# A change to a kernel

A Trainium2 kernel in Tile for eight cores. Each change is traced through the code before it is run; then its result is given, and at the end why.

## The inputs

From the reference program:

~~~python
D_MODEL = 1024
BATCH = 1
SEQ = 1024
DEPTH = 1
D_MIX = D_MODEL
D_POOL = D_MIX // 2
D_LRU = D_MIX - D_POOL
POOL_WINDOWS = (2, 4, 8, 16)
N_POOL_GROUPS = len(POOL_WINDOWS)
POOL_GROUP_WIDTH = D_POOL // N_POOL_GROUPS
LRU_HEADS = 8
LRU_BLOCK = D_LRU // LRU_HEADS
CONV_WIDTH = 4
LRU_C = 8.0
D_FF = 4 * D_MODEL
PLE_DIM = 256
RMS_EPS = 1e-6
D_IN_PROJ = D_POOL + D_LRU + D_LRU
kernel_name = "hybrid_pool_rglru_block"
_drawn_inputs = setup_float32
def setup_float32(seed: int = 0) -> dict:
    key = jax.random.key(0)
    ks = jax.random.split(key, 24)
    f32 = jnp.float32
    nrm = lambda k, shape, scale: jax.random.normal(k, shape, f32) * scale
    gain = lambda k, shape: 1.0 + 0.05 * jax.random.normal(k, shape, f32)
    L = DEPTH
    rad = jnp.sqrt(jax.random.uniform(ks[12], (L, D_LRU), f32, 0.9 ** 2, 0.999 ** 2))
    lru_L = jnp.log(rad) - jnp.log1p(-rad)
    return {
        "x": jax.random.normal(ks[0], (BATCH, SEQ, D_MODEL), f32),
        "p": jax.random.normal(ks[1], (DEPTH, BATCH, SEQ, PLE_DIM), f32),
        "norm_mix_g": gain(ks[2], (L, D_MODEL)),
        "w_in": nrm(ks[3], (L, D_MODEL, D_IN_PROJ), D_MODEL ** -0.5),
        "pool_w": nrm(ks[4], (L, N_POOL_GROUPS, POOL_GROUP_WIDTH, POOL_GROUP_WIDTH), POOL_GROUP_WIDTH ** -0.5),
        "pool_b": nrm(ks[5], (L, N_POOL_GROUPS, POOL_GROUP_WIDTH), 0.01),
        "pool_scale": gain(ks[6], (L, D_POOL)),
        "conv_w": nrm(ks[7], (L, CONV_WIDTH, D_LRU), CONV_WIDTH ** -0.5),
        "conv_b": nrm(ks[8], (L, D_LRU), 0.01),
        "gate_a_w": nrm(ks[9], (L, LRU_HEADS, LRU_BLOCK, LRU_BLOCK), LRU_BLOCK ** -0.5),
        "gate_a_b": nrm(ks[10], (L, LRU_HEADS, LRU_BLOCK), 0.01),
        "gate_x_w": nrm(ks[11], (L, LRU_HEADS, LRU_BLOCK, LRU_BLOCK), LRU_BLOCK ** -0.5),
        "gate_x_b": nrm(ks[13], (L, LRU_HEADS, LRU_BLOCK), 0.01),
        "lru_L": lru_L,
        "w_out": nrm(ks[14], (L, D_MIX, D_MODEL), D_MIX ** -0.5),
        "norm_mlp_g": gain(ks[15], (L, D_MODEL)),
        "w_up": nrm(ks[16], (L, D_MODEL, D_FF), D_MODEL ** -0.5),
        "w_down": nrm(ks[17], (L, D_FF, D_MODEL), D_FF ** -0.5),
        "norm_ple_g": gain(ks[18], (L, D_MODEL)),
        "w_ple_gate": nrm(ks[19], (L, D_MODEL, D_MODEL), D_MODEL ** -0.5),
        "b_ple_gate": nrm(ks[20], (L, D_MODEL), 0.01),
        "w_ple_proj": nrm(ks[21], (L, PLE_DIM, D_MODEL), PLE_DIM ** -0.5),
        "norm_final_g": gain(ks[22], (D_MODEL,)),
    }
def setup_float32(seed=0):
    import zlib
    import numpy as np
    out = dict(_drawn_inputs(seed))
    spreads = {}
    factors = {'pool_b': 8.0,
     'conv_b': 6.399,
     'gate_a_b': 64.0,
     'gate_x_b': 64.0,
     'norm_ple_g': 23.814,
     'b_ple_gate': 200.0}
    for name, (base, spread) in spreads.items():
        noise = np.random.default_rng([zlib.crc32(name.encode()), seed]).standard_normal(out[name].shape)
        drawn = base * np.exp(spread * noise) if base else spread * noise
        out[name] = __import__('jax').numpy.asarray(drawn.astype(out[name].dtype))
    for name, factor in factors.items():
        out[name] = (out[name] * factor).astype(out[name].dtype)
    return out
def setup_inputs():
    return {k: jnp.asarray(v).astype(jnp.bfloat16) for k, v in setup_float32(0).items()}
~~~

## The kernel

This version passes the check below.

~~~python
import contextlib
import numpy as np
import ml_dtypes
from concourse import mybir, bass
from concourse.libnrt import get_dma_mask_from_physical, logical_to_physical_core_id
ALL = ("core_a", "core_b", "hbm")
GRP = ("core_a", "core_b")
GR = [list(range(8))]
AF = mybir.ActivationFunctionType
OP = mybir.AluOpType
F32 = mybir.dt.float32
BF = mybir.dt.bfloat16
POOL_E = mybir.EngineType.Pool
EPS = 1e-6
def input_shard_spec():
    return {
        "p": (None, None, ALL, None),
        "w_up": (None, None, "hbm"),
        "w_down": (None, "hbm", None),
    }
def pool_tables():
    t = np.arange(-16, 128)[:, None]
    j = np.arange(128)[None, :]
    tabs = np.zeros((8, 144, 4, 128), np.float32)
    for r in range(8):
        for g, w in enumerate((2, 4, 8, 16)):
            band = ((j - t >= 0) & (j - t < w)).astype(np.float32)
            cnt = np.minimum(j + 1, w) if r == 0 else w
            tabs[r, :, g, :] = band / cnt - (j == t)
    tabs = np.concatenate([tabs[:, 16:], tabs[:, :16]], axis=1)
    return tabs.astype(ml_dtypes.bfloat16)
def rank_flags():
    f = np.zeros((8, 128, 16), np.float32)
    for r in range(8):
        if r:
            f[r, :, r - 1] = 1.0
        f[r, :, 8] = r == 0
        f[r, :, 9] = r != 0
    return f
def rank_core(arm, r):
    ph = logical_to_physical_core_id(arm.logical - arm.logical % 8 + r, arm.node_id_4) % 128
    return ph % 8, get_dma_mask_from_physical(int(arm) % 128, ph)
def kernel(tc, ins, outs):
    nc = tc.nc
    V, S, P, T, SY = nc.vector, nc.scalar, nc.gpsimd, nc.tensor, nc.sync
    out = outs[0]
    ENG = mybir.EngineType
    x = ins["x"][0]
    w_in = ins["w_in"][0].rearrange("(k p) c -> p k c", p=128)
    w_out = ins["w_out"][0]
    tabs = nc.inline_tensor(pool_tables(), name="pool_tabs")
    flags = nc.inline_tensor(rank_flags(), name="rank_flags")
    with (
        tc.sbuf_pool(name="cst", bufs=1) as cst,
        tc.psum_pool(name="ps", bufs=4) as ps,
        tc.psum_pool(name="pacc", bufs=4) as pacc,
    ):
        def C(shape, dt, name):
            return cst.tile(shape, dt, name=name)
        frs = contextlib.ExitStack()
        fr = frs.enter_context(tc.sbuf_pool(name="fr", bufs=1))
        wk = frs.enter_context(tc.sbuf_pool(name="wkf", bufs=2))
        def F(shape, dt, name):
            return fr.tile(shape, dt, name=name)
        xo = C([128, 1024], BF, "xo")
        xh = F([16, 1024], BF, "xh")
        pid = S.partition_id()
        prv = S.snap((pid + 7) % 8)
        S.dma_start(out=xo[:], in_=x[bass.ds(pid * 128, 128), :])
        S.dma_start(out=xh[:], in_=x[bass.ds(prv * 128 + 112, 16), :])
        flg = C([128, 16], F32, "flg")
        S.dma_start(out=flg[:], in_=flags[bass.ds(pid, 1)].rearrange("o p j -> (o p) j"))
        tab = F([128, 4, 128], BF, "tab")
        tabh = F([16, 4, 128], BF, "tabh")
        S.dma_start(out=tab[:], in_=tabs[bass.ds(pid, 1), 0:128].rearrange("o p g j -> (o p) g j"))
        S.dma_start(out=tabh[:], in_=tabs[bass.ds(pid, 1), 128:144].rearrange("o p g j -> (o p) g j"))
        v1 = C([128, 128], BF, "v1")
        V.memset(v1[:], 0.0)
        wz = C([128, 512], BF, "wz")
        V.memset(wz[:], 0.0)
        gaw = F([128, 2, 4, 128], BF, "gaw")
        V.memset(gaw[:], 0.0)
        v2 = C([128, 128], BF, "v2")
        V.memset(v2[:], 0.0)
        ones = C([1, 128], BF, "ones")
        V.memset(ones[:], 1.0)
        ident = C([128, 128], BF, "ident")
        P.memset(ident[:], 0.0)
        P.affine_select(out=ident[:], in_=ident[:], compare_op=OP.not_equal, fill=1.0, base=0,
                        pattern=[[-1, 128]], channel_multiplier=1)
        mhalf = C([128, 2], F32, "mhalf")
        P.memset(mhalf[:], -0.5)
        phalf = C([128, 1], F32, "phalf")
        P.memset(phalf[:], 0.5)
        ssq = C([128, 4], F32, "ssq")
        V.memset(ssq[:], 1.0)
        af = [F([128, 256], F32, f"af{h}") for h in range(2)]
        for h in range(2):
            V.memset(af[h][:], 0.0)
        brow = F([1, 3, 512], BF, "brow")
        P.dma_start(out=brow[:, 0, :], in_=ins["conv_b"][:])
        P.dma_start(out=brow[:, 1, :], in_=ins["gate_a_b"].rearrange("o h c -> o (h c)"))
        P.dma_start(out=brow[:, 2, :], in_=ins["gate_x_b"].rearrange("o h c -> o (h c)"))
        for g, nm in ((0, "gate_a_w"), (1, "gate_x_w")):
            gw = ins[nm][0].rearrange("(c e) i j -> e i c j", e=2)
            for e in range(2):
                P.dma_start(out=gaw[64 * e:64 * e + 64, g, :, 64 * e:64 * e + 64], in_=gw[e])
        wi = C([128, 8, 1536], BF, "wi")
        def load_wi(c0, c1):
            SY.dma_start(out=wi[:, :, c0:c1], in_=w_in[:, :, c0:c1])
        rows = lambda ap: ap.rearrange("o (k c) -> (o k) c", c=128)
        SY.dma_start(out=v1[0:8, :], in_=rows(ins["norm_mix_g"][:]))
        SY.dma_start(out=v1[24:28, :], in_=rows(ins["lru_L"][:]))
        SY.dma_start(out=v1[8:24, :], in_=ins["conv_w"][0].rearrange("j (k c) -> (j k) c", c=128))
        load_wi(512, 768)
        load_wi(768, 1024)
        load_wi(1024, 1536)
        load_wi(0, 512)
        pw = F([128, 4, 128], BF, "pw")
        SY.dma_start(out=pw[:], in_=ins["pool_w"][0].rearrange("g i o -> i g o"))
        pbrow = F([1, 512], BF, "pbrow")
        SY.dma_start(out=pbrow[:], in_=ins["pool_b"].rearrange("o g c -> o (g c)"))
        SY.dma_start(out=v2[16:20, :], in_=rows(ins["pool_scale"][:]))
        SY.dma_start(out=v2[0:8, :], in_=rows(ins["norm_mlp_g"][:]))
        SY.dma_start(out=v2[8:16, :], in_=rows(ins["norm_ple_g"][:]))
        wo = C([128, 8, 1024], BF, "wo")
        wod = w_out.rearrange("(k p) c -> p k c", p=128)
        SY.dma_start(out=wo[:, 0:4, :], in_=wod[:, 0:4, :])
        SY.dma_start(out=wo[:, 4:6, :], in_=wod[:, 4:6, :])
        gat = C([128, 8, 8], F32, "gat")
        zP = C([128, 8, 128], BF, "zP")
        rcv = C([128, 1024], BF, "rcv")
        gout = wi[:, :, 512:1536]
        up = C([128, 8, 2048], BF, "up")
        wu = ins["w_up"][0].rearrange("(k p) c -> p k c", p=128)
        dn = C([128, 16, 1024], BF, "dn")
        wd = ins["w_down"][0].rearrange("(k p) c -> p k c", p=128)
        pg = C([128, 8, 1024], BF, "pg")
        wg = ins["w_ple_gate"][0].rearrange("(k p) c -> p k c", p=128)
        pp = C([128, 2, 1024], BF, "pp")
        pown = C([128, 256], BF, "pown")
        bg = C([128, 1024], BF, "bg")
        gf = C([128, 1024], BF, "gf")
        def load_up(q):
            SY.dma_start(out=up[:, :, 512 * q:512 * q + 512], in_=wu[:, :, 512 * q:512 * q + 512])
        def rms(ss, name, p=-0.5):
            ms = cst.tile([128, 1], F32, name=name + "_ms")
            V.tensor_scalar(ms[:], ss, 1.0 / 1024, EPS, OP.mult, OP.add)
            r = cst.tile([128, 1], F32, name=name)
            V.reciprocal(r[:], ms[:])
            return ms, r
        with tc.collective(replica_groups=GR, sems=7,
                           shared_outs=[gat[:], zP[:], rcv[:], gout]) as cc:
            s_c, s_z, s_r, s_g, s_g2, s_g3, s_g4 = cc.sems
            mfr = tc.manual_schedule(engines={ENG.Activation, ENG.PE, ENG.DVE})
            mfr.__enter__()
            def warm(n):
                wps = pacc.tile([128, 512], F32, name="acc")
                for _ in range(n):
                    T.matmul(wps[:], lhsT=wz[:, 0:128], rhs=wz[:], start=True, stop=True)
            def bc(ap, n):
                return ap.rearrange("p (k o) -> p k o", o=1).broadcast_to([128, ap.shape[1], n])
            def v3(ap):
                return ap.rearrange("p (c t) -> p c t", t=128)
            warm(8)
            vps = ps.tile([128, 128], BF, name="tp")
            T.transpose(vps[:], v1[:], ident[:])
            vT = C([128, 28], F32, "vT")
            V.tensor_copy(vT[:], vps[:, 0:28])
            warm(7)
            cwd = F([128, 4, 4, 128], BF, "cwd")
            def cw(eng, j, c):
                col = vT[:, 8 + 4 * j + c:9 + 4 * j + c]
                if eng is S:
                    S.activation(cwd[:, j, c, :], ident[:], AF.Copy, scale=col)
                else:
                    eng.tensor_scalar(cwd[:, j, c, :], ident[:], col, None, OP.mult)
            lt = C([128, 32], F32, "lt")
            Lp = vT[:, 24:28]
            V.tensor_scalar(lt[:, 0:4], Lp, -1.0, None, OP.mult)
            V.tensor_tensor(lt[:, 4:8], Lp, lt[:, 0:4], OP.max)
            V.tensor_scalar(lt[:, 16:20], Lp, 0.0, None, OP.min)
            junk = F([128, 1024], BF, "junk")
            S.activation(junk[:, 512:1024], xo[:, 512:1024], AF.Square, accum_out=ssq[:, 1:2])
            V.scalar_tensor_tensor(junk[:, 0:512], xo[:, 0:512], 1.0, xo[:, 0:512], OP.mult, OP.mult, accum_out=ssq[:, 0:1])
            junkh = F([16, 1024], BF, "junkh")
            S.activation(junkh[:, 512:1024], xh[:, 512:1024], AF.Square, accum_out=ssq[0:16, 3:4])
            V.scalar_tensor_tensor(junkh[:, 0:512], xh[:, 0:512], 1.0, xh[:, 0:512], OP.mult, OP.mult, accum_out=ssq[0:16, 2:3])
            ms0 = C([128, 2], F32, "ms0")
            V.tensor_reduce(ms0[:], ssq[:].rearrange("p (a b) -> p a b", b=2), mybir.AxisListType.X, OP.add)
            V.tensor_scalar(ms0[:], ms0[:], 1.0 / 1024, EPS, OP.mult, OP.add)
            rs0 = C([128, 2], F32, "rs0")
            P.tensor_tensor(rs0[:], ms0[:], mhalf[:], OP.pow)
            for c in range(2):
                cw(V, 0, c)
                cw(V, 1, c)
            dg = F([128, 128], BF, "dg")
            V.tensor_scalar(dg[:], ident[:], rs0[:, 0:1], None, OP.mult)
            dgh = F([16, 16], BF, "dgh")
            V.tensor_scalar(dgh[:], ident[0:16, 0:16], rs0[0:16, 1:2], flg[0:16, 9:10], OP.mult, OP.mult)
            for c in range(2):
                cw(S, 2, c)
                cw(S, 3, c)
            for j in range(4):
                cw(P, j, 3)
            zT = F([128, 8, 144], BF, "zT")
            for k0, n in ((0, 3), (3, 3), (6, 2)):
                zp = ps.tile([128, 3, 144], F32, name="tp")
                for i in range(n):
                    k = k0 + i
                    T.matmul(zp[:, i, 16:144], lhsT=xo[:, 128 * k:128 * k + 128], rhs=dg[:], start=True, stop=True)
                    T.matmul(zp[:, i, 0:16], lhsT=xh[:, 128 * k:128 * k + 128], rhs=dgh[:], start=True, stop=True)
                if k0 == 3:
                    for i in range(n):
                        S.activation(zT[:, 3 + i, :], zp[:, i, :], AF.Copy, scale=vT[:, 3 + i:4 + i])
                else:
                    V.tensor_tensor(zT[:, k0:k0 + n, :], zp[:, 0:n, :], bc(vT[:, k0:k0 + n], 144), OP.mult)
            for j in range(4):
                cw(V, j, 2)
            U = F([128, 4, 131], BF, "U")
            def lproj(h):
                pr = pacc.tile([128, 2, 131], F32, name="acc")
                for c in range(2):
                    c0 = 512 + 128 * (2 * h + c)
                    for k in range(8):
                        T.matmul(pr[:, c, :], lhsT=wi[:, k, c0:c0 + 128], rhs=zT[:, k, 13:144], start=k == 0, stop=k == 7)
                V.tensor_copy(U[:, 2 * h:2 * h + 2, :], pr[:])
            xb = [F([128, 256], BF, f"xb{h}") for h in range(2)]
            def conv(h):
                xp = pacc.tile([128, 2, 128], F32, name="acc")
                for c in range(2):
                    cc_ = 2 * h + c
                    T.matmul(xp[:, c, :], lhsT=brow[:, 0, 128 * cc_:128 * cc_ + 128], rhs=ones[:], start=True, stop=False)
                    for j in range(4):
                        T.matmul(xp[:, c, :], lhsT=cwd[:, j, cc_, :], rhs=U[:, cc_, j:j + 128], start=False, stop=j == 3)
                S.copy(v3(xb[h][:]), xp[:])
            def gate_mm(h):
                ri = pacc.tile([128, 2, 2, 128], F32, name="acc")
                for g in range(2):
                    for c in range(2):
                        cc_ = 2 * h + c
                        T.matmul(ri[:, g, c, :], lhsT=brow[:, 1 + g, 128 * cc_:128 * cc_ + 128], rhs=ones[:], start=True, stop=False)
                        T.matmul(ri[:, g, c, :], lhsT=gaw[:, g, cc_, :], rhs=v3(xb[h][:])[:, c, :], start=False, stop=True)
                return ri
            def H(name):
                return [F([128, 256], F32, f"{name}{h}") for h in range(2)]
            la, aa, nt, ix, m2, mu, hl, cA = [H(n) for n in ("la", "aa", "nt", "ix", "m2", "mu", "hl", "cA")]
            a2, bb = m2, ix
            tt = [F([128, 2, 256], F32, f"tt{h}") for h in range(2)]
            ls4 = lt[:, 28:32]
            def tanh_a(h, ri):
                S.activation(tt[h][:], ri[:].rearrange("p g c t -> p g (c t)"), AF.Tanh, scale=0.5)
            def la_(h):
                V.scalar_tensor_tensor(v3(la[h][:]), v3(tt[h][:, 0, :]), 1.0, bc(ls4[:, 2 * h:2 * h + 2], 128), OP.add, OP.mult)
            def expo(h):
                S.activation(aa[h][:], la[h][:], AF.Exp)
                S.activation(nt[h][:], la[h][:], AF.Tanh, scale=-1.0)
            def ix_(h):
                V.scalar_tensor_tensor(ix[h][:], tt[h][:, 1, :], 1.0, xb[h][:], OP.add, OP.mult)
            def m_(h):
                V.tensor_copy(v3(af[h][:])[:, :, 0:1], v3(aa[h][:])[:, :, 0:1])
                V.tensor_tensor(a2[h][:], aa[h][:], aa[h][:], OP.mult)
                V.memset(v3(aa[h][:])[:, :, 0:1], 0.0)
                V.scalar_tensor_tensor(m2[h][:], a2[h][:], 1.0, nt[h][:], OP.add, OP.mult)
                mf = v3(m2[h][:])[:, :, 0:1]
                V.tensor_scalar(mf, mf, flg[:, 9:10], flg[:, 8:9], OP.mult, OP.add)
            st = C([128, 8], F32, "st")
            def cA_(h):
                V.tensor_tensor_scan(cA[h][:], aa[h][:], af[h][:], 0.0, OP.mult, OP.add)
                V.tensor_scalar(st[:, 2 * h:2 * h + 2].rearrange("p (c o) -> p c o", o=1), v3(cA[h][:])[:, :, 127:128], flg[:, 9:10], None, OP.mult)
            def hl_(h):
                V.tensor_tensor(bb[h][:], mu[h][:], ix[h][:], OP.mult)
                V.tensor_tensor_scan(hl[h][:], aa[h][:], bb[h][:], 0.0, OP.mult, OP.add)
                V.tensor_copy(st[:, 4 + 2 * h:6 + 2 * h].rearrange("p (c o) -> p c o", o=1), v3(hl[h][:])[:, :, 127:128])
            lproj(0)
            S.activation(lt[:, 8:12], lt[:, 4:8], AF.Exp, scale=-1.0)
            S.activation(lt[:, 12:16], lt[:, 8:12], AF.Ln, bias=1.0)
            S.activation(lt[:, 24:28], lt[:, 12:16], AF.Tanh)
            P.tensor_tensor(lt[:, 20:24], lt[:, 16:20], lt[:, 12:16], OP.subtract)
            P.tensor_scalar(ls4, lt[:, 20:24], 4.0, None, OP.mult)
            lproj(1)
            conv(0)
            conv(1)
            ri0 = gate_mm(0)
            ri1 = gate_mm(1)
            tanh_a(0, ri0)
            la_(0)
            expo(0)
            ix_(0)
            tanh_a(1, ri1)
            la_(1)
            m_(0)
            expo(1)
            ix_(1)
            Gp = ps.tile([128, 4, 128], F32, name="tp")
            for c in range(4):
                for k in range(8):
                    T.matmul(Gp[:, c, :], lhsT=wi[:, k, 1024 + 128 * c:1152 + 128 * c], rhs=zT[:, k, 16:144], start=k == 0, stop=k == 7)
            G = F([128, 512], F32, "G")
            m_(1)
            V.tensor_copy(v3(G[:]), Gp[:])
            cA_(0)
            cA_(1)
            g2 = F([128, 512], F32, "g2")
            P.tensor_tensor(g2[:], G[:], G[:], OP.mult)
            P.tensor_scalar(g2[:], g2[:], 0.7978845608028654 * 0.044715, 0.7978845608028654, OP.mult, OP.add)
            P.tensor_tensor(g2[:], g2[:], G[:], OP.mult)
            for h in range(2):
                S.activation(mu[h][:], m2[h][:], AF.Sqrt, scale=0.25)
            hl_(0)
            hl_(1)
            with tc.manual_schedule(engines={POOL_E}):
                inc = cc.remote_dma_broadcast_einops(gat[:], st[:], remote_sem=s_c, repeat="R p c -> S p R c")
                P.memset(wo[0:1, 6, 0:1], 0.0)
                for q in range(2):
                    P.memset(up[0:1, 0, 512 * q:512 * q + 1], 0.0)
            SY.dma_start(out=wo[:, 6:8, :], in_=wod[:, 6:8, :])
            for q in range(2):
                load_up(q)
            v2ps = ps.tile([128, 128], BF, name="tp")
            T.transpose(v2ps[:], v2[:], ident[:])
            v2T = C([128, 20], F32, "v2T")
            u_ps = ps.tile([128, 512], F32, name="tp")
            for k in range(8):
                T.matmul(u_ps[:], lhsT=zT[:, k, 16:144], rhs=wi[:, k, 0:512], start=k == 0, stop=k == 7)
            u_sb = F([128, 512], BF, "u_sb")
            S.copy(u_sb[:], u_ps[:])
            uh_ps = ps.tile([16, 512], F32, name="tp")
            for k in range(8):
                T.matmul(uh_ps[:], lhsT=zT[:, k, 0:16], rhs=wi[:, k, 0:512], start=k == 0, stop=k == 7)
            uh_sb = F([16, 512], BF, "uh_sb")
            S.copy(v2T[:], v2ps[:, 0:20])
            S.copy(uh_sb[:], uh_ps[:])
            gt = F([128, 512], F32, "gt")
            S.activation(gt[:], g2[:], AF.Tanh)
            ge = F([128, 512], F32, "ge")
            V.scalar_tensor_tensor(ge[:], gt[:], 1.0, G[:], OP.add, OP.mult)
            p1 = F([128, 512], F32, "p1")
            p2 = F([128, 512], F32, "p2")
            for h in range(2):
                hs_ = slice(256 * h, 256 * h + 256)
                V.scalar_tensor_tensor(p2[:, hs_], cA[h][:], 0.5, ge[:, hs_], OP.mult, OP.mult)
                V.scalar_tensor_tensor(p1[:, hs_], hl[h][:], 0.5, ge[:, hs_], OP.mult, OP.mult)
            d_ps = ps.tile([128, 4, 128], F32, name="tp")
            for g in range(4):
                T.matmul(d_ps[:, g, :], lhsT=u_sb[:, 128 * g:128 * g + 128], rhs=tab[:, g, :], start=True, stop=False)
                T.matmul(d_ps[:, g, :], lhsT=uh_sb[:, 128 * g:128 * g + 128], rhs=tabh[:, g, :], start=False, stop=True)
            dT = F([128, 4, 128], BF, "dT")
            S.copy(dT[:], d_ps[:])
            yp = ps.tile([128, 4, 128], F32, name="tp")
            for g in range(4):
                T.matmul(yp[:, g, :], lhsT=pbrow[:, 128 * g:128 * g + 128], rhs=ones[:], start=True, stop=False)
                T.matmul(yp[:, g, :], lhsT=pw[:, g, :], rhs=dT[:, g, :], start=False, stop=True)
            yA = C([128, 8, 128], BF, "yA")
            for g in range(4):
                S.activation(yA[:, g, :], yp[:, g, :], AF.Copy, scale=v2T[:, 16 + g:17 + g])
            cc.wait_inc(s_c, inc, acquire=[gat[:]])
            sc = C([128, 8, 8], F32, "sc")
            V.tensor_copy(sc[:], gat[:].rearrange("p r x -> p x r"))
            ss_ = C([128, 4, 8], F32, "ss_")
            f32v = lambda ap: ap.rearrange("p c r -> p (c r)")
            V.tensor_tensor_scan(f32v(ss_[:]), f32v(sc[:, 0:4, :]), f32v(sc[:, 4:8, :]), 0.0, OP.mult, OP.add)
            cm = C([128, 4, 8], F32, "cm")
            V.tensor_tensor(cm[:], ss_[:], flg[:, 0:8].rearrange("p (o r) -> p o r", o=1).broadcast_to([128, 4, 8]), OP.mult)
            car = C([128, 4], F32, "car")
            V.tensor_reduce(car[:], cm[:], mybir.AxisListType.X, OP.add)
            for c in range(4):
                cs = slice(128 * c, 128 * c + 128)
                V.scalar_tensor_tensor(yA[:, 4 + c, :], p2[:, cs], car[:, c:c + 1], p1[:, cs], OP.mult, OP.add)
            hps = [pacc.tile([128, w], F32, name="acc") for w in (512, 256, 256)]
            hof = [slice(0, 512), slice(512, 768), slice(768, 1024)]
            for n in range(3):
                T.matmul(hps[n][:], lhsT=ident[:], rhs=xo[:, hof[n]], start=True, stop=False)
            def wout(n, r):
                T.matmul(hps[n][:], lhsT=yA[:, r, :], rhs=wo[:, r, hof[n]], start=False, stop=r == 7)
            for n in range(3):
                for r in range(4):
                    wout(n, r)
            warm(6)
            mfr.__exit__(None, None, None)
            for r in range(4, 8):
                wout(0, r)
            frs.close()
            frs = contextlib.ExitStack()
            bk = frs.enter_context(tc.sbuf_pool(name="bk", bufs=1, reuse_waits="tile"))
            wk = frs.enter_context(tc.sbuf_pool(name="wkb", bufs=2, reuse_waits="tile"))
            def B(shape, dt, name):
                return bk.tile(shape, dt, name=name)
            def gT(c0):
                return v2T[:, c0:c0 + 8].rearrange("p (k o) -> p k o", o=1)
            def transp(src, gcol, dst, qq):
                tp = ps.tile([128, 2, 128], BF, name="tp")
                for k in range(2):
                    kk = 2 * qq + k
                    T.transpose(tp[:, k, :], src[:, 128 * kk:128 * kk + 128], ident[:])
                V.tensor_tensor(dst[:, 2 * qq:2 * qq + 2, :], tp[:],
                                gT(gcol)[:, 2 * qq:2 * qq + 2, :].broadcast_to([128, 2, 128]), OP.mult)
            h1 = B([128, 1024], F32, "h1")
            hb = B([128, 1024], BF, "hb")
            zO = B([128, 8, 128], BF, "zO")
            with tc.manual_schedule(engines={ENG.PE, ENG.Activation, ENG.DVE}):
                for r in range(4, 6):
                    wout(1, r)
                    wout(2, r)
                V.tensor_copy(hb[:, 0:256], hps[0][:, 0:256])
                V.tensor_copy(hb[:, 256:512], hps[0][:, 256:512])
                transp(hb, 0, zO, 0)
                transp(hb, 0, zO, 1)
                S.copy(h1[:, 0:512], hps[0][:])
                for r in range(6, 8):
                    wout(1, r)
                for r in range(6, 8):
                    wout(2, r)
                V.tensor_copy(hb[:, 512:768], hps[1][:])
                S.copy(hb[:, 768:1024], hps[2][:])
                transp(hb, 0, zO, 2)
                transp(hb, 0, zO, 3)
                S.copy(h1[:, 512:768], hps[1][:])
                S.copy(h1[:, 768:1024], hps[2][:])
            with tc.manual_schedule(engines={POOL_E}):
                for arm in tc.SwitchCoreId([POOL_E], n=256):
                    pc, mask = rank_core(arm, (arm.logical % 8) ^ 1)
                    cc.remote_dma(zP[:], zO[:], remote_sem=s_z, pid=pc, routing_id=arm.pa.rid, dma_engine_mask=0xFFFF)
                for q in range(2, 4):
                    P.memset(up[0:1, 0, 512 * q:512 * q + 1], 0.0)
                for q in range(4):
                    P.memset(dn[0:1, 4 * q, 0:1], 0.0)
                P.memset(pp[0:1, 0, 0:1], 0.0)
                P.memset(pown[0:1, 0:1], 0.0)
                P.memset(pg[0:1, 0, 0:1], 0.0)
                P.memset(bg[0:1, 0:1], 0.0)
                P.memset(gf[0:1, 0:1], 0.0)
            cc.wait_inc(s_z, 16, acquire=[zP[:]])
            for q in range(2, 4):
                load_up(q)
            for q in range(4):
                SY.dma_start(out=dn[:, 4 * q:4 * q + 4, :], in_=wd[:, 4 * q:4 * q + 4, :])
            SY.dma_start(out=pg[:], in_=wg)
            SY.dma_start(out=pp[:], in_=ins["w_ple_proj"][0].rearrange("(k p) c -> p k c", p=128))
            SY.dma_start(out=pown[:], in_=ins["p"][0, 0])
            SY.dma_start(out=bg[:], in_=ins["b_ple_gate"][0:1, :].broadcast_to([128, 1024]))
            SY.dma_start(out=gf[:], in_=ins["norm_final_g"].rearrange("(o c) -> o c", o=1).broadcast_to([128, 1024]))
            junk = B([128, 1024], F32, "junkb")
            ss1 = B([128, 1], F32, "ss1")
            S.activation(junk[:], h1[:], AF.Square, accum_out=ss1[:])
            _, rr1 = rms(ss1[:], "rr1", -1.0)
            hid = B([128, 2, 16, 128], BF, "hid")
            for side, b in ((0, 0), (0, 1), (1, 0), (1, 1), (0, 2), (0, 3), (1, 2), (1, 3)):
                    z = (zO, zP)[side]
                    up_ps = ps.tile([128, 4, 128], F32, name="tp")
                    for j in range(4):
                        f = 4 * b + j
                        for k in range(8):
                            T.matmul(up_ps[:, j, :], lhsT=up[:, k, 128 * f:128 * f + 128], rhs=z[:, k, :], start=k == 0, stop=k == 7)
                    rl = wk.tile([128, 4, 128], F32, name="rl")
                    S.activation(rl[:], up_ps[:], AF.Relu)
                    V.tensor_tensor(hid[:, side, 4 * b:4 * b + 4, :], rl[:], rl[:], OP.mult)
            snd = B([128, 1024], BF, "snd")
            dps = {}
            def down(side, n, ks):
                for k in ks:
                    T.matmul(dps[side][n][:], lhsT=hid[:, side, k, :], rhs=dn[:, k, 512 * n:512 * n + 512], start=k == 0, stop=k == 15)
            dps[1] = [pacc.tile([128, 512], F32, name="acc") for _ in range(2)]
            for k in range(16):
                for n in range(2):
                    down(1, n, [k])
            for n in range(2):
                V.tensor_copy(snd[:, 512 * n:512 * n + 512], dps[1][n][:])
            for arm in tc.SwitchCoreId([POOL_E], n=256):
                pc, mask = rank_core(arm, (arm.logical % 8) ^ 1)
                cc.remote_dma(rcv[:], snd[:], remote_sem=s_r, pid=pc, routing_id=arm.pa.rid, dma_engine_mask=0xFFFF)
            cc.wait_inc(s_r, 16, acquire=[rcv[:]])
            V.scalar_tensor_tensor(h1[:], rcv[:], rr1[:], h1[:], OP.mult, OP.add)
            dps[0] = [pacc.tile([128, 512], F32, name="acc") for _ in range(2)]
            h2 = B([128, 1024], F32, "h2")
            hb2 = B([128, 1024], BF, "hb2")
            zG = B([128, 8, 128], BF, "zG")
            ss2 = B([128, 5], F32, "ss2")
            ss3 = B([128, 5], F32, "ss3")
            P.memset(ss2[:, 4:5], EPS)
            P.memset(ss3[:, 4:5], EPS)
            down(0, 0, range(16))
            pT_ps = ps.tile([128, 2, 128], BF, name="tp")
            for k in range(2):
                T.transpose(pT_ps[:, k, :], pown[:, 128 * k:128 * k + 128], ident[:])
            pT = C([128, 2, 128], BF, "pT")
            S.copy(pT[:], pT_ps[:])
            pj = C([128, 1024], F32, "pj")
            for n in range(2):
                pjp = ps.tile([128, 512], F32, name="tp")
                for k in range(2):
                    T.matmul(pjp[:], lhsT=pT[:, k, :], rhs=pp[:, k, 512 * n:512 * n + 512], start=k == 0, stop=k == 1)
                S.activation(pj[:, 512 * n:512 * n + 512], pjp[:], AF.Copy, scale=0.5)
            def q_of(qq):
                return qq // 2, 256 * (qq % 2), slice(256 * qq, 256 * qq + 256)
            def hb_q(qq):
                n, o, cs = q_of(qq)
                V.scalar_tensor_tensor(hb2[:, cs], dps[0][n][:, o:o + 256], rr1[:], h1[:, cs], OP.mult, OP.add)
                S.activation(junk[:, cs], hb2[:, cs], AF.Square, scale=1.0 / 32, accum_out=ss2[:, qq:qq + 1])
            def h2_q(qq):
                n, o, cs = q_of(qq)
                V.scalar_tensor_tensor(h2[:, cs], dps[0][n][:, o:o + 256], rr1[:], h1[:, cs], OP.mult, OP.add)
            def rstd_of(ss, name, p=-0.5):
                ms = B([128, 1], F32, name + "_m")
                V.tensor_reduce(ms[:], ss[:], mybir.AxisListType.X, OP.add)
                r = B([128, 1], F32, name)
                P.tensor_tensor(r[:], ms[:], phalf[:, 0:1] if p > 0 else mhalf[:, 0:1], OP.pow)
                return r
            gps = [pacc.tile([128, 512], F32, name="acc") for _ in range(2)]
            def gate_half(n, kh):
                for k in range(4 * kh, 4 * kh + 4):
                    T.matmul(gps[n][:], lhsT=zG[:, k, :], rhs=pg[:, k, 512 * n:512 * n + 512], start=k == 0, stop=False)
            h3 = B([128, 1024], F32, "h3")
            hg = B([128, 1024], F32, "hg")
            fo = B([128, 1024], BF, "fo")
            rs2h = B([128, 1], F32, "rs2h")
            dstd = B([128, 128], BF, "dstd")
            def fin_a(qq):
                n, o, cs = q_of(qq)
                gg = wk.tile([128, 256], F32, name="gg", bufs=4)
                S.activation(gg[:], gps[n][:, o:o + 256], AF.Tanh, scale=rs2h[:])
                V.scalar_tensor_tensor(gg[:], gg[:], 1.0, pj[:, cs], OP.add, OP.mult)
                return gg
            def fin_b(qq, gg):
                n, o, cs = q_of(qq)
                V.tensor_tensor(h3[:, cs], gg[:], h2[:, cs], OP.add)
                P.tensor_tensor(hg[:, cs], h3[:, cs], gf[:, cs], OP.mult)
            def fin_c(qq):
                n, o, cs = q_of(qq)
                S.activation(junk[:, cs], h3[:, cs], AF.Square, scale=1.0 / 32, accum_out=ss3[:, qq:qq + 1])
            with tc.manual_schedule(engines={ENG.PE, ENG.Activation, ENG.DVE}):
                down(0, 1, range(8))
                hb_q(0)
                hb_q(1)
                transp(hb2, 8, zG, 0)
                transp(hb2, 8, zG, 1)
                h2_q(0)
                h2_q(1)
                down(0, 1, range(8, 16))
                gate_half(0, 0)
                hb_q(2)
                hb_q(3)
                transp(hb2, 8, zG, 2)
                transp(hb2, 8, zG, 3)
                gate_half(1, 0)
                std = rstd_of(ss2, "std", 0.5)
                h2_q(2)
                V.tensor_scalar(dstd[:], ident[:], std[:], None, OP.mult)
                V.reciprocal(rs2h[:], std[:])
                V.tensor_scalar(rs2h[:], rs2h[:], 0.5, None, OP.mult)
                h2_q(3)
                for n in range(2):
                    gate_half(n, 1)
                    T.matmul(gps[n][:], lhsT=dstd[:], rhs=bg[:, 512 * n:512 * n + 512], start=False, stop=True)
                g0 = fin_a(0)
                g1 = fin_a(1)
                fin_b(0, g0)
                fin_b(1, g1)
                g2 = fin_a(2)
                g3 = fin_a(3)
                fin_c(0)
                fin_c(1)
                fin_b(2, g2)
                fin_b(3, g3)
                fin_c(2)
                fin_c(3)
                rs3 = rstd_of(ss3, "rs3")
                V.tensor_scalar(fo[:, 0:576], hg[:, 0:576], rs3[:], None, OP.mult)
                S.activation(fo[:, 576:1024], hg[:, 576:1024], AF.Copy, scale=rs3[:])
            scr = B([128, 8], F32, "scr")
            ov = out[0].rearrange("(r p) d -> p r d", p=128)
            SY.dma_start(out=ov[:, 0, :], in_=fo[:])
            sg = [s_g, s_g2, s_g3, s_g4]
            def nth(mask, n):
                return sum(1 << b for b in [b for b in range(16) if mask >> b & 1][:n])
            with tc.manual_schedule(engines={POOL_E}):
                for st in range(4):
                    for arm in tc.SwitchCoreId([POOL_E], n=256):
                        r0 = arm.logical % 8
                        if st == 0 and r0:
                            pc, mask = rank_core(arm, 0)
                            for j in range(4):
                                cs = slice(256 * j, 256 * j + 256)
                                cc.remote_dma(gout[:, r0, cs], fo[:, cs], remote_sem=sg[j], pid=pc,
                                              routing_id=arm.pa.rid, dma_engine_mask=nth(mask, 8))
                        if r0 == 0:
                            cc.wait_inc(sg[st], 56, acquire=[gout[:, :, 256 * st:256 * st + 256]])
                        elif st:
                            P.memset(scr[:], 0.0)
                    cs = slice(256 * st, 256 * st + 256)
                    SY.dma_start(out=ov[:, 1:8, cs], in_=gout[:, 1:8, cs])
            frs.close()
~~~

## The check

Each version is built for the chip and then run in the instruction-level simulator with its race detector on. The run must end, and the outputs must be finite and agree with the reference within bounds. A version can fail by a data race, a semaphore race, a deadlock, NaN or inf, wrong values, a read of memory that it has not written, or a refusal by the build. The simulator fills memory that was never written with NaN and refuses most reads of bytes that still belong to an earlier tile. Tile gives a tile its slot at its first write; tiles of one tag take their slots in the order in which the code first writes them, while other ready work may be reordered; a deadlock over slots is found when the kernel is built. The race detector takes semaphore waits and drains, with what follows from them, as order. Queue order serves between TensorE's matmuls and transposes, except in the row-tile case below; on another engine it does not order a compute instruction's write after an earlier compute instruction's read, whatever the distance. It also counts as data races, when nothing orders them, two engines on one PSUM bank and 32-partition quadrant, reads included; two matmuls from different row tiles of one tiling mode into one bank and quadrant; and two Pool instructions in which different Q7 cores both read or both write the same 16 partitions, the cores being counted from each operand's start partition. A wait on an engine's compute instruction covers its earlier compute instructions. Most reads of SBUF or PSUM bytes last written under another tensor's name are refused, padding included.

## Change 1, to the kernel above

~~~diff
--- before.py
+++ after.py
@@ -36,6 +36,7 @@
             f[r, :, r - 1] = 1.0
         f[r, :, 8] = r == 0
         f[r, :, 9] = r != 0
+        f[r, :, 10] = -1e4 if r == 0 else 0.0
     return f
 def rank_core(arm, r):
     ph = logical_to_physical_core_id(arm.logical - arm.logical % 8 + r, arm.node_id_4) % 128
@@ -101,10 +102,6 @@
         P.dma_start(out=brow[:, 0, :], in_=ins["conv_b"][:])
         P.dma_start(out=brow[:, 1, :], in_=ins["gate_a_b"].rearrange("o h c -> o (h c)"))
         P.dma_start(out=brow[:, 2, :], in_=ins["gate_x_b"].rearrange("o h c -> o (h c)"))
-        for g, nm in ((0, "gate_a_w"), (1, "gate_x_w")):
-            gw = ins[nm][0].rearrange("(c e) i j -> e i c j", e=2)
-            for e in range(2):
-                P.dma_start(out=gaw[64 * e:64 * e + 64, g, :, 64 * e:64 * e + 64], in_=gw[e])
         wi = C([128, 8, 1536], BF, "wi")
         def load_wi(c0, c1):
             SY.dma_start(out=wi[:, :, c0:c1], in_=w_in[:, :, c0:c1])
@@ -114,6 +111,10 @@
         SY.dma_start(out=v1[8:24, :], in_=ins["conv_w"][0].rearrange("j (k c) -> (j k) c", c=128))
         load_wi(512, 768)
         load_wi(768, 1024)
+        for g, nm in ((0, "gate_a_w"), (1, "gate_x_w")):
+            gw = ins[nm][0].rearrange("(c e) i j -> e i c j", e=2)
+            for e in range(2):
+                SY.dma_start(out=gaw[64 * e:64 * e + 64, g, :, 64 * e:64 * e + 64], in_=gw[e])
         load_wi(1024, 1536)
         load_wi(0, 512)
         pw = F([128, 4, 128], BF, "pw")
@@ -126,7 +127,7 @@
         wo = C([128, 8, 1024], BF, "wo")
         wod = w_out.rearrange("(k p) c -> p k c", p=128)
         SY.dma_start(out=wo[:, 0:4, :], in_=wod[:, 0:4, :])
-        SY.dma_start(out=wo[:, 4:6, :], in_=wod[:, 4:6, :])
+        SY.dma_start(out=wo[:, 4:8, :], in_=wod[:, 4:8, :])
         gat = C([128, 8, 8], F32, "gat")
         zP = C([128, 8, 128], BF, "zP")
         rcv = C([128, 1024], BF, "rcv")
@@ -143,6 +144,7 @@
         gf = C([128, 1024], BF, "gf")
         def load_up(q):
             SY.dma_start(out=up[:, :, 512 * q:512 * q + 512], in_=wu[:, :, 512 * q:512 * q + 512])
+        load_up(0)
         def rms(ss, name, p=-0.5):
             ms = cst.tile([128, 1], F32, name=name + "_ms")
             V.tensor_scalar(ms[:], ss, 1.0 / 1024, EPS, OP.mult, OP.add)
@@ -198,11 +200,13 @@
             V.tensor_scalar(dg[:], ident[:], rs0[:, 0:1], None, OP.mult)
             dgh = F([16, 16], BF, "dgh")
             V.tensor_scalar(dgh[:], ident[0:16, 0:16], rs0[0:16, 1:2], flg[0:16, 9:10], OP.mult, OP.mult)
-            for c in range(2):
-                cw(S, 2, c)
-                cw(S, 3, c)
+            warm(9)
+            S.activation(lt[:, 8:12], lt[:, 4:8], AF.Exp, scale=-1.0)
+            S.activation(lt[:, 12:16], lt[:, 8:12], AF.Ln, bias=1.0)
             for j in range(4):
                 cw(P, j, 3)
+            P.tensor_tensor(lt[:, 20:24], lt[:, 16:20], lt[:, 12:16], OP.subtract)
+            P.tensor_scalar(lt[:, 28:32], lt[:, 20:24], 4.0, None, OP.mult)
             zT = F([128, 8, 144], BF, "zT")
             for k0, n in ((0, 3), (3, 3), (6, 2)):
                 zp = ps.tile([128, 3, 144], F32, name="tp")
@@ -215,6 +219,10 @@
                         S.activation(zT[:, 3 + i, :], zp[:, i, :], AF.Copy, scale=vT[:, 3 + i:4 + i])
                 else:
                     V.tensor_tensor(zT[:, k0:k0 + n, :], zp[:, 0:n, :], bc(vT[:, k0:k0 + n], 144), OP.mult)
+            for j in range(2, 4):
+                for c in range(2):
+                    cw(S, j, c)
+            S.activation(lt[:, 24:28], lt[:, 12:16], AF.Tanh)
             for j in range(4):
                 cw(V, j, 2)
             U = F([128, 4, 131], BF, "U")
@@ -248,10 +256,15 @@
             a2, bb = m2, ix
             tt = [F([128, 2, 256], F32, f"tt{h}") for h in range(2)]
             ls4 = lt[:, 28:32]
+            lsum = C([128, 4], F32, "lsum")
             def tanh_a(h, ri):
                 S.activation(tt[h][:], ri[:].rearrange("p g c t -> p g (c t)"), AF.Tanh, scale=0.5)
             def la_(h):
-                V.scalar_tensor_tensor(v3(la[h][:]), v3(tt[h][:, 0, :]), 1.0, bc(ls4[:, 2 * h:2 * h + 2], 128), OP.add, OP.mult)
+                for c in range(2):
+                    cc_ = 2 * h + c
+                    V.scalar_tensor_tensor(la[h][:, 128 * c:128 * c + 128], tt[h][:, 0, 128 * c:128 * c + 128], 1.0,
+                                           ls4[:, cc_:cc_ + 1].broadcast_to([128, 128]), OP.add, OP.mult,
+                                           accum_out=lsum[:, cc_:cc_ + 1])
             def expo(h):
                 S.activation(aa[h][:], la[h][:], AF.Exp)
                 S.activation(nt[h][:], la[h][:], AF.Tanh, scale=-1.0)
@@ -267,17 +280,15 @@
             st = C([128, 8], F32, "st")
             def cA_(h):
                 V.tensor_tensor_scan(cA[h][:], aa[h][:], af[h][:], 0.0, OP.mult, OP.add)
-                V.tensor_scalar(st[:, 2 * h:2 * h + 2].rearrange("p (c o) -> p c o", o=1), v3(cA[h][:])[:, :, 127:128], flg[:, 9:10], None, OP.mult)
             def hl_(h):
                 V.tensor_tensor(bb[h][:], mu[h][:], ix[h][:], OP.mult)
                 V.tensor_tensor_scan(hl[h][:], aa[h][:], bb[h][:], 0.0, OP.mult, OP.add)
-                V.tensor_copy(st[:, 4 + 2 * h:6 + 2 * h].rearrange("p (c o) -> p c o", o=1), v3(hl[h][:])[:, :, 127:128])
+                so = st[:, 4 + 2 * h:6 + 2 * h].rearrange("p (c o) -> p c o", o=1)
+                if h:
+                    S.copy(so, v3(hl[h][:])[:, :, 127:128])
+                else:
+                    V.tensor_copy(so, v3(hl[h][:])[:, :, 127:128])
             lproj(0)
-            S.activation(lt[:, 8:12], lt[:, 4:8], AF.Exp, scale=-1.0)
-            S.activation(lt[:, 12:16], lt[:, 8:12], AF.Ln, bias=1.0)
-            S.activation(lt[:, 24:28], lt[:, 12:16], AF.Tanh)
-            P.tensor_tensor(lt[:, 20:24], lt[:, 16:20], lt[:, 12:16], OP.subtract)
-            P.tensor_scalar(ls4, lt[:, 20:24], 4.0, None, OP.mult)
             lproj(1)
             conv(0)
             conv(1)
@@ -292,30 +303,29 @@
             m_(0)
             expo(1)
             ix_(1)
+            S.activation(st[:, 0:4], lsum[:], AF.Exp, bias=flg[:, 10:11])
             Gp = ps.tile([128, 4, 128], F32, name="tp")
             for c in range(4):
                 for k in range(8):
                     T.matmul(Gp[:, c, :], lhsT=wi[:, k, 1024 + 128 * c:1152 + 128 * c], rhs=zT[:, k, 16:144], start=k == 0, stop=k == 7)
-            G = F([128, 512], F32, "G")
             m_(1)
-            V.tensor_copy(v3(G[:]), Gp[:])
             cA_(0)
-            cA_(1)
-            g2 = F([128, 512], F32, "g2")
-            P.tensor_tensor(g2[:], G[:], G[:], OP.mult)
-            P.tensor_scalar(g2[:], g2[:], 0.7978845608028654 * 0.044715, 0.7978845608028654, OP.mult, OP.add)
-            P.tensor_tensor(g2[:], g2[:], G[:], OP.mult)
             for h in range(2):
                 S.activation(mu[h][:], m2[h][:], AF.Sqrt, scale=0.25)
+            G = F([128, 512], F32, "G")
+            g2 = F([128, 512], F32, "g2")
+            gsq = F([128, 512], F32, "gsq")
+            S.activation(v3(G[:]), Gp[:], AF.Copy, scale=0.5)
+            S.activation(v3(gsq[:]), Gp[:], AF.Square)
             hl_(0)
             hl_(1)
+            V.scalar_tensor_tensor(g2[:], gsq[:], 1.0 / 0.044715, G[:], OP.add, OP.mult)
+            cA_(1)
             with tc.manual_schedule(engines={POOL_E}):
                 inc = cc.remote_dma_broadcast_einops(gat[:], st[:], remote_sem=s_c, repeat="R p c -> S p R c")
-                P.memset(wo[0:1, 6, 0:1], 0.0)
-                for q in range(2):
+                for q in range(1, 4):
                     P.memset(up[0:1, 0, 512 * q:512 * q + 1], 0.0)
-            SY.dma_start(out=wo[:, 6:8, :], in_=wod[:, 6:8, :])
-            for q in range(2):
+            for q in range(1, 4):
                 load_up(q)
             v2ps = ps.tile([128, 128], BF, name="tp")
             T.transpose(v2ps[:], v2[:], ident[:])
@@ -324,23 +334,23 @@
             for k in range(8):
                 T.matmul(u_ps[:], lhsT=zT[:, k, 16:144], rhs=wi[:, k, 0:512], start=k == 0, stop=k == 7)
             u_sb = F([128, 512], BF, "u_sb")
+            S.copy(v2T[:], v2ps[:, 0:20])
             S.copy(u_sb[:], u_ps[:])
             uh_ps = ps.tile([16, 512], F32, name="tp")
             for k in range(8):
                 T.matmul(uh_ps[:], lhsT=zT[:, k, 0:16], rhs=wi[:, k, 0:512], start=k == 0, stop=k == 7)
             uh_sb = F([16, 512], BF, "uh_sb")
-            S.copy(v2T[:], v2ps[:, 0:20])
             S.copy(uh_sb[:], uh_ps[:])
             gt = F([128, 512], F32, "gt")
-            S.activation(gt[:], g2[:], AF.Tanh)
+            S.activation(gt[:], g2[:], AF.Tanh, scale=2.0 * 0.7978845608028654 * 0.044715)
             ge = F([128, 512], F32, "ge")
             V.scalar_tensor_tensor(ge[:], gt[:], 1.0, G[:], OP.add, OP.mult)
             p1 = F([128, 512], F32, "p1")
             p2 = F([128, 512], F32, "p2")
             for h in range(2):
                 hs_ = slice(256 * h, 256 * h + 256)
-                V.scalar_tensor_tensor(p2[:, hs_], cA[h][:], 0.5, ge[:, hs_], OP.mult, OP.mult)
-                V.scalar_tensor_tensor(p1[:, hs_], hl[h][:], 0.5, ge[:, hs_], OP.mult, OP.mult)
+                V.tensor_tensor(p2[:, hs_], cA[h][:], ge[:, hs_], OP.mult)
+                P.tensor_tensor(p1[:, hs_], hl[h][:], ge[:, hs_], OP.mult)
             d_ps = ps.tile([128, 4, 128], F32, name="tp")
             for g in range(4):
                 T.matmul(d_ps[:, g, :], lhsT=u_sb[:, 128 * g:128 * g + 128], rhs=tab[:, g, :], start=True, stop=False)
@@ -421,8 +431,6 @@
                 for arm in tc.SwitchCoreId([POOL_E], n=256):
                     pc, mask = rank_core(arm, (arm.logical % 8) ^ 1)
                     cc.remote_dma(zP[:], zO[:], remote_sem=s_z, pid=pc, routing_id=arm.pa.rid, dma_engine_mask=0xFFFF)
-                for q in range(2, 4):
-                    P.memset(up[0:1, 0, 512 * q:512 * q + 1], 0.0)
                 for q in range(4):
                     P.memset(dn[0:1, 4 * q, 0:1], 0.0)
                 P.memset(pp[0:1, 0, 0:1], 0.0)
@@ -431,8 +439,6 @@
                 P.memset(bg[0:1, 0:1], 0.0)
                 P.memset(gf[0:1, 0:1], 0.0)
             cc.wait_inc(s_z, 16, acquire=[zP[:]])
-            for q in range(2, 4):
-                load_up(q)
             for q in range(4):
                 SY.dma_start(out=dn[:, 4 * q:4 * q + 4, :], in_=wd[:, 4 * q:4 * q + 4, :])
             SY.dma_start(out=pg[:], in_=wg)
~~~

### Trace

1. Hunks in order.
   - `rank_flags` column 10 becomes -1e4 for rank 0 and 0 elsewhere.
   - The four `gaw` loads move from the Pool queue to SY.
   - `wo[:, 4:8]` is loaded at once, and `load_up(0)` is issued early without a gate.
   - `warm(9)` is added. The softplus Exp and Ln, the two Pool ops on `lt`, and the Tanh on `lt[:, 24:28]` move up. The `cw(S, ...)` calls move after `zT`.
   - `la_` becomes two instructions per half with `accum_out=lsum`.
   - `st[:, 0:4]` comes from `Exp(lsum + flg[:, 10])`, and `st[:, 6:8]` from ScalarE.
   - The `Gp` evacuation moves to ScalarE with a new tile `gsq`. GELU is refactored and `cA_(1)` moves later.
   - The `up` gates become q=1..3 and their later twins go. The `v2T` copy moves up. `p1` moves to Pool and `p2` to `tensor_tensor`.

2. Does the carry product stay equal? Before, `cA` started from `af[0]=aa[0]`, with `aa[0]` zeroed for the scan, so `cA[127]` was the product of all 128 `aa`, times `flg 9`. Now `lsum` column cc_ sums `la` over its 128 steps, and `aa = Exp(la)`, so `Exp(lsum)` is that product. On rank 0 the bias -1e4 gives exp = 0, matching the factor 0; on ranks 1..7 the bias is 0. `flg` is loaded with all 16 columns and is F32, and the bias slice `flg[:, 10:11]` is [128,1]. The values agree.

3. Does `accum_out` read an unwritten `lsum`? The Trainium skill describes an accumulator output as a separate accumulator read with no inputs, writing where the accumulator goes, so prior bytes are not read. The kernel's sum of squares uses the same instruction with a final `OP.mult` and gets a sum, so the fold is addition. Columns 0,1 are written by `la_(0)` and 2,3 by `la_(1)`; all four precede `S.activation(st[:, 0:4], lsum[:], ...)`. The `in1` operand `ls4[:, cc_:cc_+1].broadcast_to([128, 128])` has step 0 in the free dimension, with dim 0 untouched. Legal and written.

4. GELU: `G = 0.5x`, `gsq = x²`, `g2 = (x² + 1/0.044715)·0.5x`. The Tanh scale 2·0.79788·0.044715 gives 0.79788·(0.044715x³ + x). `ge = (tanh+1)·0.5x` already has the half, and `p1`, `p2` drop their 0.5. The values are unchanged. `v3(G[:])` and `Gp[:]` are both [128,4,128].

5. Softplus: `lt[:, 4:8]` and `lt[:, 16:20]` are written by VectorE before the Exp and the Pool subtract. `lt[:, 28:32]` is the same four columns as `ls4`, written before `la_(0)`. `lt[:, 24:28]` has no reader.

6. Is there a cycle between the fixed ACT, PE and DVE orders? ACT runs Exp into `st`, Sqrt of `m2[0]` and `m2[1]`, `G`, `gsq`, then the copy of `hl[1]`. DVE runs `m_(1)`, `cA_(0)`, `hl_(0)`, `hl_(1)`, `g2`, `cA_(1)`. Sqrt needs `m_(1)`, which is earlier on DVE; `hl_` needs Sqrt; the copy needs `hl_(1)`; `g2` needs `gsq`, which precedes that copy. PE finishes `Gp` from `zT` and `wi` alone. Earlier, ACT's `zT` slice waits only for PE, and its deferred `cw` calls feed `conv(0)`, which comes later. No cycle.

7. PSUM slots. `acc` has 4: warms 0,1,2; `pr` 3 then 0; `xp` 1,2; `ri0` 3, `ri1` 0; `hps` 1,2,3; `warm(6)` 0 after `tanh_a(1)`. `tp`: `vps` 0, `zp` 1,2,3, `Gp` 0, `v2ps` 1, `u_ps` 2, `uh_ps` 3, `d_ps` 0 after both ACT reads of `Gp`, `yp` 1 after the `v2T` copy. Each is freed by an instruction earlier in its reader's order. No bank gets two evacuating engines at once: `Gp` is read by ACT alone and `v2ps` by ACT alone.

8. Space: `gsq` adds 2048 B and `lsum` 32 B. `cst` with 32-byte rounding:
   - `xo` through `ident` 4160, three small tiles 96, `wi` 24576, `wo` 16384: 45216.
   - `gat`, `zP`, `rcv` 4352; `up`, `dn` 65536; `pg` 16384; `pp` 4096; `pown` 512; `bg`, `gf` 4096: 140192.
   - `vT` through `v2T` 480; `yA` 2048; `sc`, `ss_`, `cm`, `car` 544; `rr1` pair 64; `pT`, `pj` 4608: 147936.

   `fr`:
   - `xh`, `tab`, `tabh`, `gaw`, `af` 8192; `brow`, `pw`, `pbrow` 5120; `cwd` 4096; the junks 4096; `dg`, `dgh` 288.
   - `zT` 2304; `U` 1056; `xb` 1024; eight pairs 16384; `tt` 4096; `G`, `g2`, `gsq` 6144; `u_sb`, `uh_sb` 2048; `gt`, `ge`, `p1`, `p2` 8192; `dT` 1024. Sum 64064.

   The total is 212000 B. The Trainium skill gives 224 KiB less 16 KiB scratch, about 208 KiB. It fits with about 800 B; the `bk` and `wkb` phase is smaller. Small builder-owned constants would be the only threat, and none are printed.

9. `gout` aliases `wi[:, :, 512:1536]`, into which peers write at the end. Does the removed VectorE read of `Gp` lose rank 0's proof that its `wi` reads ended? The broadcast reads all of `st`, including columns 6:8 written by the ACT copy. On ACT's queue this follows the `G` activation, which waited for the `Gp` matmuls, and `lproj` is earlier on PE. A wait on that copy covers its predecessors. The chain survives; `u_ps` and `uh_ps` read only columns 0:512, outside `gout`.

10. DMAs: `gaw` loads follow its memset as a tracked write-after-write, bf16 to bf16 with no cast, which a SY transfer allows; partition 64·e is in dim 0. `load_up(0)` fills columns 0:512 with no earlier writer. For q=1..3, the memset touches column 512·q and the load covers it afterwards. `wo[:, 4:8]` replaces two loads exactly.

11. `P.tensor_tensor(p1, hl, ge)` takes SBUF operands only and starts at partition 0, so Pool core ranges coincide. The four `yA` instructions wait on it through Tile; `hl`, `ge` and `p1` keep their names. Pool's wait for `ge` comes after the broadcast in code and ACT does not need `p1`, so it closes no loop.

12. Forecast: no fault is found. The riskiest new access is the ACT read of `lsum` into `st[:, 0:4]`, closed by the four `accum_out` writes in `la_(0)` and `la_(1)`. The residual doubt is the SBUF margin of about 800 bytes.

Verdict before the run: it passes the check (chance of passing: 84 in 100).

### Result

The version passed the check.

## Why change 1 passed

A near version failed with a data race:

~~~text
concourse.bass_interp.WorkerRaceCondition: Worker process crashed during simulation: 1 (exit code 1)
Worker 1 raised bass_rust.RaceCondition: Multi-core race on wi_150: prior op issued by core 0, current op issued by core 6 (detected on core 0)
WRITE(wi_150) without proper synchronization with prior op READ(wi_150) which is core 0 PE instruction #231, but this WRITE is only synchronized with core 0 PE instructions through #218.
Prior Instruction I-3631 :  PE Ldweights in=[dt.bfloat16@wi_150_set+10240:[[12288, 128], [1, 128]]] tile_size=(128, 128) tile_position=(0, 0)  layer=timed_kernel
[cut]
~~~

From that version to this one:

~~~diff
--- before.py
+++ after.py
@@ -284,5 +284,9 @@
                 V.tensor_tensor(bb[h][:], mu[h][:], ix[h][:], OP.mult)
                 V.tensor_tensor_scan(hl[h][:], aa[h][:], bb[h][:], 0.0, OP.mult, OP.add)
-                V.tensor_copy(st[:, 4 + 2 * h:6 + 2 * h].rearrange("p (c o) -> p c o", o=1), v3(hl[h][:])[:, :, 127:128])
+                so = st[:, 4 + 2 * h:6 + 2 * h].rearrange("p (c o) -> p c o", o=1)
+                if h:
+                    S.copy(so, v3(hl[h][:])[:, :, 127:128])
+                else:
+                    V.tensor_copy(so, v3(hl[h][:])[:, :, 127:128])
             lproj(0)
             lproj(1)
~~~

The risky place is reader order on `wi`. `gout = wi[:, :, 512:1536]`, so at the end cores 1..7 write into core 0's `wi`, whose columns 1024:1536 feed the `Gp` matmuls. Core 6 exchanges `zP` and `rcv` only with core 7, so what core 0 tells it is the `st` broadcast.

In the earlier passing kernel VectorE copied `Gp` into `G` before its `hl_` copies into `st`. This change moves the read to `S.activation(v3(G[:]), Gp[:], ...)`.

In the near version, `st[:, 0:4]` came from an ACT Exp ahead of that activation, and `st[:, 4:8]` from VectorE, whose `hl_` work needed `mu`, `ix` and `aa` but no `Gp`. The broadcast could leave before `Gp` was done. The message fits: the read is at 10240 = 6·1536 + 1024, the k=6, c=0 `Gp` weights, PE #231, while the write by core 6 was ordered only through #218.

Here `S.copy(so, v3(hl[h][:])[:, :, 127:128])` follows the `G` and `gsq` activations on ACT. The broadcast reads all of `st`, so it waits for this copy. The check's rule that a wait on an engine's compute instruction covers its earlier compute instructions carries the order to the `G` activation, which waited for the `Gp` matmuls. Later `wi` reads use columns 0:512, outside `gout`.

On a chip. No chip run of this version is shown, and a pass in the simulator leaves that open.

The trace in hindsight. Step 9 decided it: it named the `gout` alias, the lost VectorE read of `Gp`, and the ACT copy into `st` that restores the order. Its last step nevertheless ranked the `lsum` read as riskiest; the near run shows the `wi` order was the access that failed when the copy was left on VectorE.

Step 6 is false at "ACT's `zT` slice waits only for PE": it also reads `scale=vT[:, 3 + i:4 + i]`, which VectorE writes. That copy is early, so no cycle follows. The slot walk in step 7 and the 212000-byte sum in step 8 recount correctly. The pass settles the SBUF doubt for the build.

To carry over. When a PSUM evacuation moves to another engine, check whether a message that lets peers overwrite the matmul's source still depends on an instruction after that evacuation; here moving the last write into `st` to the same engine restored that dependence.
